# A change to a kernel

A Trainium2 kernel in Tile. Each change is traced through the code before it is run; then its result is given, and at the end why.

## The inputs

From the reference program:

~~~python
D_MODEL = 1024
BATCH = 1
SEQ = 512
DEPTH = 2
N_GROUPS = 4
GROUP_WIDTH = D_MODEL // N_GROUPS
D_MIX = N_GROUPS * GROUP_WIDTH
HEAD_DIM = 64
CHUNK = 64
EPS = 1e-6
MASK_VALUE = -1e30
MIN_POS = 1e-30
HA = GROUP_WIDTH // HEAD_DIM
DK_A = HEAD_DIM
DV_A = HEAD_DIM
HB = GROUP_WIDTH // HEAD_DIM
DK_B = HEAD_DIM // 2
DV_B = HEAD_DIM
GLA_GATE_RANK = 16
GLA_GATE_NORMALIZER = 16.0
HC = GROUP_WIDTH // HEAD_DIM
MLA_Q_RANK = 256
MLA_KV_RANK = 128
MLA_NOPE = 64
MLA_ROPE = 32
MLA_V = HEAD_DIM
ROPE_THETA = 10000.0
Q_BLOCK = 128
HD = GROUP_WIDTH // HEAD_DIM
DK_D = HEAD_DIM
DV_D = HEAD_DIM
GDN_CONV = 4
D_FF = 2816
FFN_CONV = 3
IN_SPLITS = (
    HA * DK_A, HA * DK_A, HA * DV_A, HA * DV_A,
    HB * DK_B, HB * DK_B, HB * DV_B, GLA_GATE_RANK, HB * DV_B,
    MLA_Q_RANK, MLA_KV_RANK, MLA_ROPE,
    HD * DK_D, HD * DK_D, HD * DV_D, HD, HD, HD * DV_D,
)
D_IN = sum(IN_SPLITS)
N_A_LAYERS = DEPTH // 2
N_B_LAYERS = DEPTH - N_A_LAYERS
MAIN_W = (3 * D_MODEL) // 4
def setup_inputs(seed=0):
    out = dict(first_inputs(seed))
    for name, value in second_inputs(seed + 1).items():
        if name != "x":
            out[name + "_2"] = value
    return out
def setup_inputs(seed=0):
    import zlib
    import numpy as np
    out = dict(_drawn_inputs(seed))
    spreads = {}
    factors = {'mla_q_norm_g': 2.733,
     'mem_2': 2.969,
     'a_norm_2': 8.0,
     'a_q_norm_2': 8.0,
     'a_k_norm_2': 8.0,
     'a_lambda_q1_2': 8.0,
     'a_lambda_k1_2': 6.183,
     'a_lambda_k2_2': 5.481,
     'a_subln_2': 8.0,
     'kv_norm_2': 8.0,
     'b_norm_2': 8.0,
     'mem_norm_2': 8.0,
     'mem_w_kv_2': 2.918,
     'mem_q_norm_2': 8.0,
     'mem_k_norm_2': 8.0}
    for name, (base, spread) in spreads.items():
        noise = np.random.default_rng([zlib.crc32(name.encode()), seed]).standard_normal(out[name].shape)
        drawn = base * np.exp(spread * noise) if base else spread * noise
        out[name] = jnp.asarray(drawn.astype(out[name].dtype))
    for name, factor in factors.items():
        out[name] = (out[name] * factor).astype(out[name].dtype)
    return out
~~~

## The kernel

This version passes the check below. Parts that the changes do not touch are left out, as marked.

~~~python
from contextlib import ExitStack
import collections
import heapq
import math
import numpy as np
import concourse.bass as bass
import concourse.tile as tile
from concourse import mybir
F32 = mybir.dt.float32
F32R = mybir.dt.float32r
U32 = mybir.dt.uint32
I32 = mybir.dt.int32
# ... lines 13 to 15 left out
PSUM = bass.MemoryType.PSUM
S = 512
D = 1024
NT = S // 128
# ... lines 20 to 25 left out
OFF = dict(aq=0, af=256, ai=512, ag=768, bq=1024, bk=1152, bv=1280, bc=1536, bg=1552,
           cq=1808, ckv=2064, ckr=2192, dq=2224, dk=2480, dv=2736, db=2992, da=2996, dz=3000)
LEVELS = (32, 16, 8, 4, 2, 1)
def shape_constants():
    p = np.arange(128)
    c = {}
    same = (p[:, None] // 64) == (p[None, :] // 64)
# ... lines 33 to 40 left out
    for m in LEVELS:
        lv.append(((r[:, None] // (2 * m)) == (i64[None, :] // (2 * m)))
                  & ((r[:, None] // m) % 2 == 0) & ((i64[None, :] // m) % 2 == 1))
    lv.append(r[:, None] == i64[None, :])
    c["lev"] = np.concatenate(lv, axis=1)
# ... lines 46 to 50 left out
    c["rst"] = np.broadcast_to((i64 != 0).reshape(1, 64), (128, 64))
# ... lines 52 to 60 left out
    c["inv2"] = np.broadcast_to(inv2.reshape(1, 8), (128, 8))
# ... lines 62 to 71 left out
_ROWS = [("mq", 4), ("mkv", 2), ("lb", 4), ("bgk", 2), ("hc", 6), ("f0", 66), ("g0", 24), ("pad", 20),
# ... lines 73 to 82 left out
def pack(I):
# ... lines 84 to 87 left out
    rows = {"mq": f("mla_q_norm_g"), "mkv": f("mla_kv_norm_g"), "lb": f("hgrn_lb_logits"), "bgk": f("gla_b_gk"),
            "hc": np.stack([np.concatenate([h, h]) for h in heads]), "pad": z(20), "pad2": z(38),
            "f0": f("ffn_conv_w")[0], "f1": f("ffn_conv_w")[1], "g0": f("gdn_conv_w")[0], "g1": f("gdn_conv_w")[1]}
    prow = np.concatenate([rows[k].reshape(-1, 128) for k, _ in _ROWS])
# ... lines 92 to 94 left out
    pbc = np.concatenate([bcs[k].reshape(-1) for k, _ in _BCS])
    w = f("w_in")
    wsm = np.concatenate([w[:, :, OFF[k]:OFF[k] + n] for k, n in (("bc", 16), ("db", 8), ("ckr", 32))], axis=2)
    return {"consts": CONST_ARR, "neg": NEG_ARR, "prow": np.ascontiguousarray(prow),
# ... lines 99 to 119 left out
def run(gen):
    for _ in gen:
# ... lines 122 to 129 left out
class Clocks:
# ... lines 131 to 134 left out
    def alloc(self, t, tag, bufs):
        name = t.tensor.name
        live = self.slots.setdefault(tag, [])
        at = 0.0
# ... lines 139 to 143 left out
        live.append(name)
# ... lines 145 to 168 left out
        at = 0.0 if e == "DMA" else self.T[e]
        after = lambda x: x[0] + (self.HOP if x[1] != e else 0.0)
# ... lines 171 to 189 left out
    ps, pn = dims[0]
# ... lines 191 to 212 left out
class Plan:
# ... lines 214 to 219 left out
    def mask(self, ap):
        key = (ap.tensor.name, ap.offset, tuple(ap.ap))
        if key not in self.masks:
            whole = ap.tensor.name not in self.tags or ap.tensor.name.startswith("ps")
            self.masks[key] = 1 if whole else _mask(ap)
        return self.masks[key]
    def add(self, eng, kind, fn, args, kw):
# ... lines 227 to 230 left out
        if "out" not in kw:
            op.outs.append(args[0])
# ... lines 233 to 235 left out
        preds, op.tiles, op.new = {}, [], []
        for wr, lst in ((False, op.ins), (True, op.outs)):
            for a in lst:
                nm = a.tensor.name
                if nm in self.tile_ops:
                    if not self.tile_ops[nm]:
                        op.new.append(nm)
                    if nm not in op.tiles:
                        op.tiles.append(nm)
                        self.tile_ops[nm].append(op.n)
                if nm in self.skip:
                    continue
                m = self.mask(a)
# ... lines 249 to 254 left out
                acc.append((op.n, m, wr))
        op.succs, op.soft = [], []
        for i in preds:
            self.ops[i].succs.append(op.n)
        for nm in op.tiles:
            i = self.tile_ops[nm][0]
            if i != op.n and i not in preds:
                preds[i] = None
                self.ops[i].soft.append(op.n)
        op.preds = list(preds)
        self.ops.append(op)
# ... lines 266 to 272 left out
        psum = any(a.tensor.name.startswith("ps") for a in op.ins)
# ... lines 274 to 312 left out
    def feasible(self):
        ops = self.ops
        used = dict.fromkeys((tag for tag, _ in self.tags.values()), 0)
# ... lines 316 to 319 left out
        while heap:
            op = ops[heapq.heappop(heap)]
            full = [self.tags[nm][0] for nm in op.new if used[self.tags[nm][0]] >= self.tags[nm][1]]
            if full:
                blocked.setdefault(full[0], []).append(op.n)
# ... lines 325 to 342 left out
    def order(self):
# ... lines 344 to 348 left out
        out, self.total, _ = self.simulate(rank, rank)
# ... lines 350 to 352 left out
    def simulate(self, rank, prio):
# ... lines 354 to 357 left out
        seq, load, free, first, done = {}, {}, {}, {}, {}
        left, tend, span = {}, {}, {}
        for nm, uses in self.tile_ops.items():
            left[nm], tend[nm] = len(uses), 0.0
            if uses:
                span[nm] = (rank[uses[0]], max(rank[n] for n in uses))
                seq.setdefault(self.tags[nm][0], []).append(nm)
        pos, bufs = {}, dict(self.tags.values())
        for tag, names in seq.items():
            names.sort(key=lambda nm: span[nm][0])
            free[tag] = [0.0] * bufs[tag]
            done[tag] = [False] * len(names)
            ends, load[tag], first[tag] = [], [], 0
            for k, nm in enumerate(names):
# ... lines 372 to 374 left out
                load[tag].append(len(ends))
        def can(nm):
            tag = self.tags[nm][0]
            ld, dn = load[tag], done[tag]
# ... lines 379 to 381 left out
        def take(nm):
            tag = self.tags[nm][0]
            heapq.heappop(free[tag])
            ld, dn, k = load[tag], done[tag], pos[nm]
# ... lines 386 to 391 left out
        def drop(nm, t):
            tag = self.tags[nm][0]
            heapq.heappush(free[tag], t)
            ld, dn, k = load[tag], done[tag], pos[nm]
# ... lines 396 to 407 left out
        at = [0.0] * len(ops)
        table, bw = None, 0.0
        cols, window, slow, boost, tiling = 0.0, 0, True, False, None
# ... lines 411 to 418 left out
        while len(out) < len(ops):
# ... lines 420 to 425 left out
            while later[e] and later[e][0][0] <= t:
                _, n = heapq.heappop(later[e])
# ... lines 428 to 433 left out
            while ready[e]:
# ... lines 435 to 445 left out
                if wait is not None:
                    if wait < math.inf:
                        heapq.heappush(later[e], (wait, n))
                    else:
                        blocked.setdefault(tag, []).append(n)
                    continue
                if e == "ACT" and op.func in self.TABLES and self.TABLES[op.func] != table and at[n] + self.PATIENCE > t:
                    skipped.append((p, n))
                    continue
                if boost and op.dense < 0.9 and e == "PE":
                    skipped.append((p, n))
# ... lines 457 to 477 left out
            if e == "PE":
# ... lines 479 to 483 left out
                recent.append((start + cost, self.columns(op)))
# ... lines 485 to 495 left out
            out.append(op)
# ... lines 497 to 530 left out
class Net:
    def __init__(self, ctx, tc, I, out, dbg=None, upto=None):
        self.tc, self.nc, self.I, self.out, self.dbg = tc, tc.nc, I, out, dbg
# ... lines 534 to 539 left out
        self.V, self.A, self.G = eng("DVE", nc.vector), eng("ACT", nc.scalar), eng("POOL", nc.gpsimd)
        self.PE, self.SP = eng("PE", nc.tensor), eng("DMA", nc.sync)
# ... lines 542 to 565 left out
    def when(self, *tiles):
        return max(self.clk.wrote[t.tensor.name][0] for t in tiles)
# ... lines 568 to 592 left out
    def p4(self, shape=(128, 1024), dt=F32, tag="w"):
        return self.new(self.pools[tag], self.bufs[tag], shape, dt, "p4" + tag, f"p4{tag}_")
# ... lines 595 to 603 left out
    def ps(self, tag, shape=(128, 512)):
        return self.new(self.pps[tag], {"A": 3, "S": 3, "D": 2}[tag], shape, F32, "ps" + tag, f"ps{tag}_")
    def dump(self, name, ap):
        if self.dbg is not None and name in self.dbg:
            self.SP.dma_start(out=self.dbg[name], in_=ap)
    def mm(self, out, lhsT, rhs, start=True, stop=True):
        self.PE.matmul(out, lhsT, rhs, start=start, stop=stop)
# ... lines 611 to 614 left out
    def tt(self, out, a, b, op, eng=None):
        (eng or self.V).tensor_tensor(out=out, in0=a, in1=b, op=op)
    def mul(self, out, a, b, eng=None):
        self.tt(out, a, b, ALU.mult, eng)
# ... lines 619 to 622 left out
    def ts(self, out, a, s1, op0, s2=None, op1=None, eng=None):
# ... lines 624 to 626 left out
        (eng or self.V).tensor_scalar(**kw)
    def stt(self, out, a, s, b, op0, op1):
        self.V.scalar_tensor_tensor(out=out, in0=a, scalar=s, in1=b, op0=op0, op1=op1)
    def act(self, out, in_, f, **k):
        self.A.activation(out, in_, f, **k)
    def rsum(self, out, in_, op=ALU.add):
        self.V.tensor_reduce(out=out, in_=in_, axis=AX.X, op=op)
    def rstd(self, ss, n, plus=EPS):
        w = ss.shape[1]
        ms = self.st([128, w])
        self.ts(ms, ss, 1.0 / n, ALU.mult, plus, ALU.add, self.G)
        r = self.st([128, w])
        self.G.tensor_tensor(out=r, in0=ms, in1=self.mhalf[:, 0:1].broadcast_to([128, w]), op=ALU.pow)
# ... lines 640 to 651 left out
    def split_twice(self, dst, lo, src, scale):
        for i in range(2):
            a, b = slice(i * 64, i * 64 + 64), slice(64 - i * 64, 128 - i * 64)
            sc = scale if isinstance(scale, float) else scale[a]
            self.G.memset(lo[b, i].bitcast(F32), 0.0)
            self.part(dst[a, i], lo[a, i], src[a], sc)
            self.V.tensor_copy(dst[b, i], dst[a, i])
# ... lines 659 to 663 left out
    def mm2(self, ps, a, b, more=False):
        self.mm(ps, a, b[0], True, False)
        self.mm(ps, a, b[1], False, not more)
# ... lines 667 to 685 left out
    def mm3(self, out, a, b, start, stop):
        self.mm(out, a[0], b[0], start, False)
        self.mm(out, a[0], b[1], False, False)
        self.mm(out, a[1], b[0], False, stop)
    def bcast_row(self, row, n, tag="w"):
# ... lines 691 to 700 left out
    def htiles(self, tag):
        return [[self.p4([128, 2, S], F32R, tag) for _ in range(KT // 2)] for _ in range(2)]
    def trans_split(self, xn, h, t):
        for g in range(2):
            ps = self.ps("S")
# ... lines 706 to 711 left out
    def next_norm(self, steps, grow, tag, tmp="w", gb=None, lag=2):
# ... lines 713 to 715 left out
        for t, _ in enumerate(steps):
            xn = self.p4(tag=tmp)
            self.xr.append(self.norm_tok(self.xt[t], gb, xn))
            xns.append(xn)
# ... lines 720 to 725 left out
    def hp(self, h, k, c0, c1):
        return h[0][k // 2][:, k % 2, c0:c1], h[1][k // 2][:, k % 2, c0:c1]
    def fm(self, h, w, M=128):
        ps = self.ps("A")
        for k in range(KT):
            self.mm3(ps[:M], (w[0][:, k, :], w[1][:, k, :]), self.hp(h, k, 0, S), k == 0, k == KT - 1)
        return ps
    def fm_first(self, h, ws, rest):
        pss = [self.ps("A") for _ in ws]
        for c in (0, S // 2):
            for ps, w in zip(pss, ws):
                for k in range(KT):
                    self.mm3(ps[:, c:c + S // 2], (w[0][:, k, :], w[1][:, k, :]), self.hp(h, k, c, c + S // 2),
# ... lines 739 to 741 left out
        return pss
    def project(self, items):
        for i, (_, make) in enumerate(items):
            views = next((v for v, _ in items[i + 1:] if v), [])
# ... lines 746 to 755 left out
    def i_tm(self, h, Wv, N, evac, nt=NT, get=None, last=None):
        get = get or self.hp
# ... lines 758 to 787 left out
    def setup(self):
        nc, I = self.nc, self.I
        cw = CONST_ARR.shape[1]
        cs = self.cst([128, cw], name="consts")
        self.K = {k: cs[:, o:o + w] for k, (o, w) in CONST_OFF.items()}
        self.ident = self.K["ident"]
        self.heads = {dk: self.K[f"hd{dk}"] for dk in (32, 64)}
        self.xt = [self.p4(tag="p") for _ in range(NT)]
# ... lines 796 to 801 left out
        for t in (2, 3):
            self.preload(first[t - 2], eng=self.G)
# ... lines 804 to 806 left out
        self.V.memset(self.mhalf, -0.5)
        self.cs = cs
    def setup1(self):
        I, cs = self.I, self.cs
        self.SP.dma_start(out=cs[:, 128:], in_=I["consts"][:, 128:])
        rw = self.p2([128, 2, 128])
        self.SP.dma_start(out=rw, in_=I["prow"].rearrange("(a p) c -> p a c", p=128))
        cols = self.cst([128, 256], name="cols")
        ps = self.ps("S")
# ... lines 816 to 837 left out
        self.h01 = self.cst([128, 2, 128])
        self.V.memset(self.h01, 0.0)
        self.V.memset(self.h01[0:64, 0, :], 1.0)
        self.V.memset(self.h01[64:128, 1, :], 1.0)
        self.nones = self.cst([128, 128], F32R)
        self.ts(self.nones, self.ident, 0.0, ALU.mult, -1.0, ALU.add)
        lo = ROW_OFF["lb"]
        L0, L1 = cols[:, lo:lo + 2], cols[:, lo + 2:lo + 4]
        self.hcol = cols[:, ROW_OFF["hc"]:ROW_OFF["hc"] + 6]
        for p0 in (0, 64):
            self.V.memset(self.hcol[p0:p0 + 16, 0:2], 1.0)
        m = self.st([128, 2])
        self.tt(m, L0, L1, ALU.max)
        e = self.st([128, 4])
        self.sub(e[:, 0:2], L0, m)
        self.sub(e[:, 2:4], L1, m)
        self.act(e, e, AF.Exp)
        s = self.st([128, 2])
        self.add(s, e[:, 0:2], e[:, 2:4])
        self.V.reciprocal(s, s)
        p = self.st([128, 4])
        self.mul(p[:, 0:2], e[:, 0:2], s)
        self.mul(p[:, 2:4], e[:, 2:4], s)
        self.lb = self.cst([128, 4])
        self.sub(self.lb[:, 0:2], p[:, 0:2], p[:, 0:2])
        c = self.st([128, 2])
        self.add(c, p[:, 0:2], p[:, 2:4])
        self.sub(self.lb[:, 2:4], c, p[:, 0:2])
        self.oml = self.cst([128, 4])
        self.ts(self.oml, self.lb, -1.0, ALU.mult, 1.0, ALU.add)
    def to_mixT(self, o, kt0, pst):
        for g in range(2):
            ps = self.ps(pst)
            for t in range(NT):
                self.tr(ps[:, t * 128:(t + 1) * 128], o[:, t, g * 128:(g + 1) * 128])
            mt = self.p4([128, 2, S], F32R)
            self.split(mt[:, 0, :], mt[:, 1, :], ps)
            self.mixT[kt0 + g] = mt
    def finish(self, o, gate, kt0, pst):
        sq = self.p4()
        self.act(sq, o, AF.Square)
        ss = self.st([128, 16])
        self.rsum(ss, sq.rearrange("p (a d) -> p a d", d=64))
        yield lambda: gate.get("done")
        r = self.rstd(ss, 64)
        self.mul(o, o, gate["gate"])
        yield self.when(r)
        ov = o.rearrange("p (a d) -> p a d", d=64)
        self.mul(ov, ov, r.unsqueeze(2).broadcast_to([128, 16, 64]))
        yield self.when(o)
        self.to_mixT(o.rearrange("p (t c) -> p t c", t=NT), kt0, pst)
    def cumulate(self, b):
        keep = self.p2()
        self.ts(keep.rearrange("p (c j) -> p c j", j=64), self.K["rst"].unsqueeze(1).broadcast_to([128, 8, 64]),
                1.0, ALU.mult, eng=self.G)
        for s in range(0, b.shape[1], S):
            self.V.tensor_tensor_scan(b[:, s:s + S], keep, b[:, s:s + S], 0.0, ALU.mult, ALU.add)
    def gate_done(self, T, f, g):
        self.act(T["gate"], T["gate"], f)
        gv = T["gate"].rearrange("p (a d) -> p a d", d=64)
        self.mul(gv, gv, g.unsqueeze(1).broadcast_to([128, 16, 64]), self.G)
        T["done"] = True
    def gla_core(self, q, k, b, v, dk, scale, out):
        W = q.shape[1]
        n2 = W // S
        hp = 128 // dk
        ns = NT * n2
        bv = lambda t, m: t.rearrange("p (x two m) -> p x two m", two=2, m=m)
        AT = self.p4()
        vv = v.rearrange("p (t h d) -> p t h d", t=NT, h=4)
        rows = lambda r: slice(r * dk, r * dk + dk)
        prow = lambda c: slice((c % 2) * 64, (c % 2) * 64 + 64)
        fcol = lambda j, c: slice(j * S + c * 64, j * S + c * 64 + 64)
        scol = lambda c, j: slice(((c // 2) * n2 + j) * 64, ((c // 2) * n2 + j) * 64 + 64)
        a3 = lambda t: t.rearrange("p (a d) -> p a d", d=64)
        big = lambda: self.p4() if n2 == 2 else self.p2()
        def decays(m):
            E = big()
            bb, ee = bv(b, m), bv(E, m)
            ref = bb[:, :, 0, m - 1:m].broadcast_to([128, W // (2 * m), m])
# ... lines 918 to 935 stand in the diff
        self.act(kd, kd, AF.Exp)
        self.mul(kd, kd, k)
        qk = big()
        self.mul(qk, q, k, self.G)
        el = self.st([128, nc8])
        self.act(el, b3[:, :, 63], AF.Exp)
        yield self.when(kd)
        kdt = self.p4([128, n2, NT, 128])
        for j in range(n2):
            ps = self.ps("S")
# ... lines 946 to 952 stand in the diff
            for j in range(n2):
                self.mm(ps[:, (t * n2 + j) * hp:(t * n2 + j + 1) * hp],
                        qk[:, j * S + t * 128:j * S + (t + 1) * 128], self.heads[dk])
        dg = self.st([128, 16])
        self.act(dg, ps[:, 0:16], AF.Copy)
        St = self.p4([128, 8, n2, 64])
        self.V.memset(St[:, 0], 0.0)
        us = [self.ps("S", [128, ns * 64]) for _ in range(2)]
        for c2 in range(4):
            for j in range(n2):
                for c in (2 * c2, 2 * c2 + 1):
                    for r in range(hp):
                        self.mm(us[c % 2][rows(r), scol(c, j)], kdt[prow(c), j, c // 2, r * dk:(r + 1) * dk],
                                vv[prow(c), c // 2, j * hp + r, :])
        for c in range(7):
            for j in range(n2):
                self.stt(St[:, c + 1, j, :], St[:, c, j, :], el[:, j * 8 + c:j * 8 + c + 1],
# ... lines 970 to 987 stand in the diff
                self.mul(E, E, q)
            yield self.when(E)
        o = self.p4()
        ov = o.rearrange("p (a r d) -> p r a d", r=hp, d=64)
        for r0 in range(0, hp, 2):
            pss = [self.ps("S", [128, ns * 64]) for _ in range(2)]
            for c2 in range(4):
                for j in range(n2):
                    for c in (2 * c2, 2 * c2 + 1):
                        for i in range(2):
                            self.mm(pss[i][prow(c), scol(c, j)], E[rows(r0 + i), fcol(j, c)], St[rows(r0 + i), c, j, :])
            for i in range(2):
                self.act(ov[:, r0 + i], a3(pss[i]), AF.Copy, scale=scale)
        for half in range(2):
            ps = self.ps("S")
            for c2 in range(half * 2, half * 2 + 2):
                for h in range(4):
                    for c in (2 * c2, 2 * c2 + 1):
                        a0 = (c2 * 4 + h) * 64
                        o0 = ((c2 - half * 2) * 4 + h) * 64
                        self.mm(ps[prow(c), o0:o0 + 64], AT[prow(c), a0:a0 + 64], vv[prow(c), c2, h, :])
            s = slice(half * 512, half * 512 + 512)
            self.stt(o[:, s], ps, scale, o[:, s], ALU.mult, ALU.add)
        out.append(o)
    def hgrn_items(self, l, W, h, T):
        def start():
            for k in "fkqvg":
                T[k] = self.p4(tag="p")
            T.update(b=T["f"], gate=T["g"])
        def forget(j):
            def evac(ps):
                s = slice(j * S, (j + 1) * S)
                self.act(T["f"][:, s], ps, AF.Sigmoid)
                self.act(T["k"][:, s], ps, AF.Sigmoid, scale=-1.0)
            return evac
        def decay():
            f, k = T["f"], T["k"]
            for j in range(2):
                s = slice(j * S, (j + 1) * S)
                lb, oml = self.lb[:, l * 2 + j:l * 2 + j + 1], self.oml[:, l * 2 + j:l * 2 + j + 1]
                self.ts(f[:, s], f[:, s], oml, ALU.mult, lb, ALU.add)
                self.ts(k[:, s], k[:, s], oml, ALU.mult)
            tiny = 2.0 ** -60
            f2 = self.p4()
            self.ts(f2, f, 1e-30, ALU.max, tiny, ALU.min)
            self.ts(f, f, tiny, ALU.max)
            self.act(f, f, AF.Ln)
            self.act(f2, f2, AF.Ln, scale=2.0 ** 60)
            self.add(f, f, f2)
            self.cumulate(f)
        c = lambda t: slice(t * 256, (t + 1) * 256)
        into = lambda key: lambda t, ps: self.act(T[key][:, c(t)], ps, AF.Copy)
        return [self.i_do(start)] + \
            [self.i_fm(h, self.cols(W, OFF["af"] + j * 128, 128), forget(j)) for j in range(2)] + \
            [self.i_do(decay)] + \
            [self.i_fm(h, self.cols(W, OFF["aq"] + j * 128, 128),
                       lambda ps, j=j: self.act(T["q"][:, j * S:(j + 1) * S], ps, AF.Silu)) for j in range(2)] + \
            [self.i_tm(h, self.cols(W, OFF["ai"], 256), 256, into("v")),
             self.i_do(lambda: [self.hgrn_core(l, T)])], \
            [self.i_tm(h, self.cols(W, OFF["ag"], 256), 256, into("g"),
                       last=lambda: self.gate_done(T, AF.Sigmoid, self.hg[l]))]
    def hgrn_core(self, l, T):
        out = []
        yield from self.gla_core(T["q"], T["k"], T["b"], T["v"], 64, 64 ** -0.5, out)
        self.dump(f"oa{l}", out[0])
        yield from self.finish(out[0], T, 0, "S")
    def gla_items(self, l, W, h, T):
        def start():
            T["qk"], T["v"], T["gate"] = (self.p4(tag="p") for _ in range(3))
            T.update(q=T["qk"][:, 0:512], k=T["qk"][:, 512:1024])
            b = T["b"] = self.p2()
            ps = self.ps("A")
            self.mm(ps, self.w2[:, l, :], self.sm[0:16, :])
            z = self.p2()
            self.ts(b, ps, self.col("bgk", l), ALU.add)
            self.act(z, b, AF.Abs)
            self.act(z, z, AF.Exp, scale=-1.0)
            self.act(z, z, AF.Ln, bias=1.0)
            self.stt(b, b, 0.0, z, ALU.min, ALU.subtract)
            self.ts(b, b, 1.0 / 16.0, ALU.mult)
# ... lines 1068 to 1070 left out
        return [self.i_do(start)] + \
            [self.i_fm(h, self.cols(W, OFF["b" + key], 128), lambda ps, key=key: self.act(T[key], ps, AF.Copy))
             for key in "qk"] + \
            [self.i_tm(h, self.cols(W, OFF["bv"], 256), 256, into("v")),
# ... lines 1075 to 1096 left out
    def rope_fm(self, ps, dst):
        t = self.p2()
        self.mul(t[64:96, :], ps[96:128, :], self.K["rope"][96:128, :])
        self.mul(dst[64:96, :], ps[64:96, :], self.K["rope"][64:96, :])
        self.add(dst[64:96, :], dst[64:96, :], t[64:96, :])
    def softmax(self, qT, kT, nk, scale, causal, s_out):
        ps = self.ps("S")
        if isinstance(kT, tuple):
            self.mm2(ps[:, :nk], qT, kT, causal)
        else:
            self.mm(ps[:, :nk], qT, kT, True, not causal)
        if causal:
            self.mm(ps[:, nk - 128:nk], self.identr, self.negc, False, True)
# ... lines 1110 to 1116 left out
        if s_out is None:
            self.V.reciprocal(s, s)
            self.ts(e[:, :nk], e[:, :nk], s[:, 0:1], ALU.mult)
        return e
    def evac(self, out, ps):
        if self.turn % 2:
            self.act(out, ps, AF.Copy)
        else:
            self.V.tensor_copy(out, ps)
        self.turn += 1
    def head_units(self, score, v, nk, done):
        units = []
        box = {}
        for hd in range(4):
            for t in range(NT):
                n = nk(t) // 128
                def second(e, hd=hd, t=t, n=n):
# ... lines 1134 to 1147 left out
                    for j in range(n):
                        q0 = first(j) * 128
                        for i in (1, 0):
                            a, b = box[i]
                            src = a[:, j, q0:S] if j < 2 else b[:, 128:384] if j == 2 else b[:, 384:512]
                            self.mm(po[i * 64:i * 64 + 64, q0:S], v(hd - 1 + i, j), src, j == 0, j == n - 1)
                    done(hd // 2, po)
                units.append((lambda hd=hd, t=t: score(hd, t), second))
        return units
    def pv(self, e, vs, out):
        n = len(vs)
        ps = self.ps("D")
# ... lines 1160 to 1163 left out
        for j in range(n):
            self.mm(out, eT[:, j * 128:(j + 1) * 128], vs[j], j == 0, j == n - 1)
    def pipe(self, units, depth=2):
        held = []
        for first, second in units:
            held.append((second, first()))
# ... lines 1170 to 1172 left out
            yield self.when(held[0][1]) if len(held) == depth else 0.0
        while held:
            sec, x = held.pop(0)
            sec(x)
            if held:
                yield self.when(held[0][1])
    def mla_items(self, l, W, h, T):
        def start():
            T["cn"] = [self.p4([128, 2, 384]) for _ in range(2)]
# ... lines 1182 to 1190 left out
    def mla_proj(self, l, T):
        I = self.I
        cn2 = T["cn"]
        cn = [cn2[t // 2][:, t % 2, :] for t in range(NT)]
        cT = [self.p4([128, 2, S], F32R) for _ in range(3)]
# ... lines 1196 to 1204 left out
        self.SP.dma_start(out=raw, in_=I["mla_w_ukv"][l].rearrange("p (h two d) -> p h two d", h=4, two=2))
        khi = self.new(self.pwh, 4, [128, 2, 4, 64], F32R, "wh", "wh")
        klo = self.new(self.pwl, 4, [128, 2, 4, 64], F32R, "wl", "wl")
        rv = raw.rearrange("p h two d -> p two h d")
        self.A.copy(khi, rv)
        self.sub(klo, rv, khi.bitcast(F32))
        yield self.when(cn2[1])
        for j in range(3):
            ps = self.ps("S")
# ... lines 1214 to 1217 left out
        yield self.when(*cT)
        cpart = lambda j, c0=0, c1=S: (cT[j][:, 0, c0:c1], cT[j][:, 1, c0:c1])
        q2, k2 = ([self.p4([128, 2, S], tag="w") for _ in range(2)] for _ in range(2))
# ... lines 1221 to 1230 left out
        wk = [w.rearrange("p two h d -> p two (h d)") for w in (khi, klo)]
        for pr in range(2):
            ps = self.ps("A")
            self.mm3(ps, [w[:, 0, pr * 128:(pr + 1) * 128] for w in wk], cpart(2), True, True)
            for i in range(2):
                kt = kT[pr * 2 + i]
                self.act(kt[0:64, :], ps[i * 64:i * 64 + 64, :], AF.Copy)
                self.G.tensor_copy(kt[64:96, :], self.kr[64:96, :])
# ... lines 1239 to 1244 left out
    def mla_core(self, l, T):
# ... lines 1246 to 1249 left out
        def done(pr, ps):
# ... lines 1251 to 1253 left out
        yield from self.pipe(self.head_units(score, lambda hd, j: v[:, j * 256 + hd * 64:j * 256 + hd * 64 + 64],
                                             lambda t: (t + 1) * 128, done))
    def gdn_views(self, l, W):
        return [self.cols(W, OFF["dq"] + c * 128, 128) for c in range(6)]
    def gdn_items(self, l, W, h, rest, T):
        outs = []
        views = self.gdn_views(l, W)
        def conv(c, ps):
            if c % 2 == 0:
                outs.append(self.p4(tag="p"))
# ... lines 1264 to 1269 left out
        def first():
            ws = [self.wload(v) for v in views[:2]] + [self.small_w(l)]
            pss = self.fm_first(h, ws, rest)
            for c in range(2):
                conv(c, pss[c])
            self.small_done(pss[2])
# ... lines 1276 to 1298 left out
    def gdn(self, l, qkv, T0):
        K = self.K
        qT, kraw, vraw = qkv
        bc16 = lambda a: a.unsqueeze(2).broadcast_to([128, 16, 64])
        v3 = lambda t: t.rearrange("p (a d) -> p a d", d=64)
        ps = self.ps("D")
# ... lines 1305 to 1312 left out
        self.V.reciprocal(beta, beta)
        self.ts(nbeta, beta, -1.0, ALU.mult)
        self.add(g, ba[:, :, 4:8], self.dtb[l].unsqueeze(1).broadcast_to([128, NT, 4]))
# ... lines 1316 to 1321 left out
        self.stt(g, g, -1.0, ea.unsqueeze(1).broadcast_to([128, NT, 4]), ALU.mult, ALU.mult)
# ... lines 1323 to 1325 left out
        ps = self.ps("D")
        for i, w in enumerate((K["le"], K["gt"], self.h01[:, 0, :], self.h01[:, 1, :])):
            self.mm(ps[:, i * 16:(i + 1) * 16], w, gf)
# ... lines 1329 to 1344 left out
        sta = lambda a: a.rearrange("p (a s) -> p s a", s=2).unsqueeze(3).broadcast_to([128, 2, 8, 64])
        m64 = lambda key: K[key].unsqueeze(1).broadcast_to([128, 16, 64])
        m4 = lambda key: K[key].unsqueeze(1).unsqueeze(1).broadcast_to([128, 2, 8, 64])
        self.mul(v4(gm), m4("gt64"), sta(gf), self.G)
        yield self.when(gm)
        for half in range(2):
            s = slice(half * 512, half * 512 + 512)
            ps = self.ps("D")
            self.mm(ps, K["le"], gm[:, s])
            self.act(lm[:, s], ps, AF.Exp)
        self.mul(v4(sq), m4("gt64"), sta(nbetaf), self.G)
        yield self.when(rk)
        self.mul(v3(k), v3(k), bc16(rk))
        yield self.when(k)
# ... lines 1359 to 1361 left out
        yield self.when(kT, lm)
# ... lines 1363 to 1370 left out
        def batch(fn, evac, rows_by_head=False):
            for part in ((0, 1),) if rows_by_head else ((0,), (1,)):
                pss = {half: self.ps("D") for half in part}
                for c2 in range(4):
                    for h2 in range(2):
                        for c in (2 * c2, 2 * c2 + 1):
                            for half in part:
                                h = half + 2 * h2
                                s = slot(h, c)
                                fn(pss[half][prs(c), s.start - half * 512:s.stop - half * 512], h, c)
                for half in part:
                    evac(pss[half], slice(half * 512, half * 512 + 512))
        batch(lambda o, h, c: self.mm(o, kT[hr(h), fc(h, c)], kT[hr(h), fc(h, c)]),
# ... lines 1384 to 1393 left out
        self.V.memset(Tb, 0.0)
        self.V.memset(Tb[:, 0:256:17], 1.0)
        self.mul(v4(gm), m4("le64"), sta(gf), self.G)
        self.mul(v3(q), v3(q), bc16(eb))
        yield self.when(gm)
        for half in range(2):
            s = slice(half * 512, half * 512 + 512)
            ps = self.ps("D")
            self.mm(ps, K["gt"], gm[:, s])
            self.act(lmT[:, s], ps, AF.Exp)
        self.mul(v3(lmT), v3(lmT), m64("le64"))
        yield self.when(q)
        batch(lambda o, h, c: self.mm(o, kT[hr(h), fc(h, c)], qT[hr(h), fc(h, c)]),
# ... lines 1407 to 1411 left out
        self.mul(v3(v), v3(v), bc16(betaf), self.G)
        yield self.when(Nb)
        N4 = Nb.rearrange("p (i j) -> p i j", j=16)
        T4 = Tb.rearrange("p (i j) -> p i j", j=16)
        for i in range(1, 16):
            tv = tmp[:, :i * i].rearrange("p (c j) -> p c j", j=i)
            self.mul(tv, N4[:, i:i + 1, 0:i].broadcast_to([128, i, i]),
                     T4[:, 0:i, 0:i].rearrange("p j c -> p c j"))
            self.rsum(T4[:, i, 0:i], tv)
        self.V.tensor_copy(Tt.rearrange("p (c i) -> p c i", c=16), T4.rearrange("p i c -> p c i"))
        T, P = self.p4(), self.p4()
        self.V.memset(T, 0.0)
        self.V.memset(P, 0.0)
# ... lines 1425 to 1435 left out
        yield self.when(Ns, P)
        batch(lambda o, h, c: self.mm(o, Ns[prs(c), slot(h, c)], P[prs(c), slot(h, c)]),
              lambda ps, s: self.act(Y[:, s], ps, AF.Copy))
        yield self.when(Y)
        batch(lambda o, h, c: self.mm(o, T[prs(c), slot(h, c)], Y[prs(c), slot(h, c)]),
              lambda ps, s: self.add(P[:, s], ps, P[:, s]))
        batch(lambda o, h, c: self.mm(o, Y[prs(c), slot(h, c)], T[prs(c), slot(h, c)]),
              lambda ps, s: self.add(T[:, s], ps, T[:, s]))
        yield self.when(T, P)
        Y = self.p2([128, 16, 32])
        quarter = lambda t, p0, h, c, x0: t[(c % 2) * 64 + p0:(c % 2) * 64 + p0 + 32, slot(h, c).start + x0:slot(h, c).start + x0 + 32]
        def corner(fn, out):
            ps = self.ps("D", [128, 16, 32])
            for c2 in range(4):
                for h in range(4):
                    for c in (2 * c2, 2 * c2 + 1):
# ... lines 1452 to 1454 left out
        corner(lambda o, h, c: self.mm(o, quarter(N, 32, h, c, 0), quarter(P, 32, h, c, 32)), Y)
        corner(lambda o, h, c: self.mm(o, quarter(T, 0, h, c, 0), Y[(c % 2) * 64:(c % 2) * 64 + 32, slot(h, c).start // 64]),
# ... lines 1457 to 1460 left out
        self.mul(v3(kbe), v3(k), bc16(sc), self.G)
        self.mul(v3(k), v3(k), bc16(er))
        kd = k
        yield self.when(P, v)
        batch(lambda o, h, c: self.mm(o, P[prs(c), slot(h, c)], v[prs(c), tslot(h, c)]),
# ... lines 1466 to 1468 left out
        pss = [self.ps("D") for _ in range(2)]
        for c2 in range(4):
            for h2 in range(2):
                for c in (2 * c2, 2 * c2 + 1):
                    for h in (2 * h2, 2 * h2 + 1):
                        o0 = (c2 * 2 + h2) * 64
                        self.mm(pss[c % 2][hr(h), o0:o0 + 64], kbe[prs(c), tslot(h, c)], P[prs(c), slot(h, c)])
        for par in range(2):
            self.act(wv[:, par], pss[par].rearrange("p (t x) -> p t x", t=NT), AF.Copy, scale=-1.0)
        vn, Sa = u, self.p4([128, 8, 2, 64])
        self.V.memset(Sa[:, 0], 0.0)
        yield self.when(wT, u)
        for c in range(8):
            pss = [self.ps("D", [128, 128]) for _ in range(2)]
            for h in range(4):
                self.mm(pss[h % 2][prs(c), (h // 2) * 64:(h // 2) * 64 + 64], wT[hr(h), wslot(h, c)],
                        Sa[hr(h), c, h // 2, :])
            for s_ in range(2):
                z = slice(slot(s_, c).start, slot(s_, c).start + 128)
                self.add(vn[prs(c), z], pss[s_][prs(c), :], u[prs(c), z])
            if c == 7:
                break
            yield self.when(vn)
            ps = self.ps("D", [128, 128])
            for h in range(4):
                self.mm(ps[hr(h), (h // 2) * 64:(h // 2) * 64 + 64], kd[prs(c), tslot(h, c)], vn[prs(c), slot(h, c)])
# ... lines 1495 to 1498 left out
            yield self.when(Sa)
# ... lines 1500 to 1503 left out
        self.ts(rq8, rq, 64 ** -0.5, ALU.mult, eng=self.G)
        batch(lambda ps, h, c: self.mm(ps, qeT[hr(h), fc(h, c)], Sa[hr(h), c, h // 2, :]),
              lambda ps, s: self.act(o4[:, s.start // 512], ps.rearrange("p (a d) -> p a d", d=64), AF.Copy), True)
        yield self.when(vn)
        batch(lambda ps, h, c: self.mm(ps, aT[prs(c), slot(h, c)], vn[prs(c), slot(h, c)]),
# ... lines 1509 to 1513 left out
    def load_x(self, gate, tag):
        xs = []
        for t in range(NT):
            x = self.p4(tag=tag)
            self.V.tensor_copy(x[:, 0:1], gate[:, t:t + 1])
            self.SP.dma_start(out=x, in_=self.xd[t])
            xs.append(x)
# ... lines 1521 to 1525 left out
    def residual_norm(self, t, ps2, gb, tag):
# ... lines 1527 to 1531 left out
        self.ts(m0, ss[:, 0:1], 1.0 / D, ALU.mult, EPS, ALU.add, self.G)
# ... lines 1533 to 1540 left out
    def out_part(self, W, lhs, order, c):
        views = [self.out_rows(W, k0, c) for k0 in order]
        def gen():
            ws = [self.wload(v) for v in views]
            self.ahead()
            for t in range(NT):
                ps = self.ps("A")
                for n, w in enumerate(ws):
# ... lines 1549 to 1555 left out
    def out_proj(self, W, lhs, order, done, first, second, then):
# ... lines 1557 to 1565 left out
        for i, v in enumerate(views[:-1]):
            w = self.wload(v)
            n = i % len(order)
            if i >= len(order) and n >= late:
                hold.append((n, w))
# ... lines 1571 to 1577 left out
        for t in range(NT):
# ... lines 1579 to 1582 left out
            if t == NT - 1:
                self.preload(*then, eng=self.G)
            done(t, [ps0[t], ps1[t]])
            yield t
    def ffn_views(self, l):
        I = self.I
        return [self.cols(I[k][l], f * 128, 128) for f in range(NF) for k in ("ffn_w_gate", "ffn_w_up")]
    def ffn(self, l, h, rest, then):
        I = self.I
# ... lines 1592 to 1602 left out
        for f in range(NF):
# ... lines 1604 to 1613 left out
            acts.append(a)
# ... lines 1615 to 1619 left out
    def layer1(self, l, steps):
        I = self.I
        W = I["w_in"][l]
# ... lines 1623 to 1646 left out
    def setup2(self):
        nc, I = self.nc, self.I
# ... lines 1649 to 1664 left out
        self.V.tensor_copy(pf, pi_)
        n32 = lambda: self.st([128, NT * 8])
        a = n32()
        self.mul(a.rearrange("p (t i) -> p t i", t=NT), pf.unsqueeze(2).broadcast_to([128, NT, 8]),
                 self.K["inv2"].unsqueeze(1).broadcast_to([128, NT, 8]))
# ... lines 1670 to 1715 left out
        for i, tab in enumerate((cos2, sin2)):
            for t in range(NT):
                self.mul(self.rot[:, i, t].rearrange("p w (b d) -> p w b d", b=2), g4,
                         tab[:, t * 8:(t + 1) * 8].unsqueeze(1).unsqueeze(1).broadcast_to([128, 2, 2, 8]), self.G)
    def mem_h(self, l, h):
        I = self.I
        gb = self.bcast_row(I["mem_norm_2"][l], D)
        h.extend([self.p4([128, 4, 256], F32R) for _ in range(2)] for _ in range(2))
        for t in range(2):
# ... lines 1725 to 1728 left out
            yield self.when(xn)
            for g in range(2):
                ps = self.ps("S")
# ... lines 1732 to 1735 left out
    def mem_items(self, l):
# ... lines 1737 to 1741 left out
        def keys(t, ps):
# ... lines 1743 to 1748 left out
            self.mul(h3(kt), h3(ps), r.unsqueeze(2).broadcast_to([128, 4, 64]))
# ... lines 1750 to 1768 left out
        ps = self.ps("S")
# ... lines 1770 to 1776 left out
    def mem_q_tok(self, t, src, qn):
# ... lines 1778 to 1783 left out
        self.mul(h3(d), h3(src), r.unsqueeze(2).broadcast_to([128, 4, 64]))
    def mem_qT(self, l, qn):
        qT = [self.p4([128, 2, S], F32R) for _ in range(2)]
        for pr in range(2):
            ps = self.ps("S")
# ... lines 1789 to 1792 left out
    def mem_units(self, qT, kv, done):
# ... lines 1794 to 1798 left out
        return self.head_units(score, lambda hd, j: kv[2][:, j * 256 + hd * 64:j * 256 + hd * 64 + 64],
                               lambda t: 256, done)
    def mem_gates(self, h, W, c0, gm):
        def evac(ps):
            gm.append(self.p2())
            self.act(gm[-1], ps, AF.Silu)
        return [self.i_fm(h, self.cols(W, c0 + i * 128, 128), evac) for i in range(2)]
    def mem_out(self, gm, y, tag):
        def done(pr, ps):
# ... lines 1808 to 1810 left out
        return done
    def a_views(self):
        return [self.cols(self.I["a_w_in_2"][0], 3 * 512, 256)[:, k:k + 4] for k in (0, 4)]
    def layer_a(self, steps):
        I = self.I
        W = I["a_w_in_2"][0]
# ... lines 1817 to 1825 left out
        def qk_items(p, out, tag):
            q2 = []
            def evac(part):
                def f(t, ps):
                    if part == 0 and t % 2 == 0:
                        q2.append(self.p4([128, 2, 8, 64]))
# ... lines 1832 to 1836 left out
            def rotate(t, q):
# ... lines 1838 to 1842 left out
                self.mul(q, q, r.unsqueeze(2).broadcast_to([128, 8, 64]))
                qr = q.rearrange("p (w h) d -> p w h d", w=2)[:, :, :, 0:16]
                tc, ts = self.p2([128, 2, 4, 16]), self.p2([128, 2, 4, 16])
                tb = lambda i: self.rot[:, i, t].unsqueeze(2).broadcast_to([128, 2, 4, 16])
                self.mul(tc, qr, tb(0))
                self.mul(ts, qr, tb(1))
                self.sub(qr[:, :, :, 0:8], tc[:, :, :, 0:8], ts[:, :, :, 8:16], self.G)
                self.add(qr[:, :, :, 8:16], tc[:, :, :, 8:16], ts[:, :, :, 0:8], self.G)
# ... lines 1851 to 1853 left out
        def turn(q2, out, tag):
            yield self.when(*q2)
            qkT = [[self.p4([128, 2, S], F32R, tag) for _ in range(2)] for _ in range(2)]
            low = [self.p4([128, 2, S], F32R, tag) for _ in range(2)]
            for s_ in range(4):
                ps = self.ps("S")
# ... lines 1860 to 1868 left out
        on = []
        def attn(p, qkT):
            units = []
            on.append(self.p4([128, NT, 2, 128]))
            for t in range(NT):
                nk = (t + 1) * 128
                box = {}
                for i in range(2):
                    hd = 2 * p + i
                    def first(t=t, nk=nk, i=i):
# ... lines 1879 to 1882 left out
                        self.V.reciprocal(s, s)
# ... lines 1884 to 1888 left out
                    def second(e, t=t, i=i, hd=hd, box=box):
# ... lines 1890 to 1895 left out
                        if i == 1:
# ... lines 1897 to 1902 left out
                            self.mul(dst, po3, r.unsqueeze(2).broadcast_to([128, 2, 128]))
                    units.append((first, second))
            yield from self.pipe(units, 1)
        def mem_query():
# ... lines 1907 to 1909 left out
            yield self.when(qn)
            qmT.extend(self.mem_qT(0, qn))
        gate, gm, y = [], [], [None] * 8
        def gates(g):
            def evac(t, ps):
                if t == 0:
                    gate.append(self.p4([128, NT, 256]))
                self.act(gate[g][:, t, :], ps, AF.Copy)
            def last():
                self.act(gate[g], gate[g], AF.Silu)
                gv = gate[g].rearrange("p t (h d) -> p (t h) d", d=128)
                self.mul(gv, gv, self.sub8.unsqueeze(1).broadcast_to([128, 8, 128]), self.G)
            return self.i_tm(h, self.cols(W, 2560 + g * 256, 256), 256, evac, last=last)
        def outputs(q):
            self.mul(gate[q], gate[q], on[q].rearrange("p t h d -> p t (h d)"))
            yield self.when(gate[q])
            for k in range(2):
                y[q * 2 + k] = self.emit_y(gate[q][:, :, k * 128:(k + 1) * 128], "p")
        qk = [[] for _ in range(3)]
# ... lines 1929 to 1959 left out
        ps = self.ps("S")
# ... lines 1961 to 1975 left out
    def layer_b(self, steps):
        I = self.I
# ... lines 1978 to 1983 left out
        v = [self.p4([128, 2, 512]) for _ in range(2)]
        v2 = self.p4([128, NT, 256])
        kv, qmT, gm = [], [], []
        def keys(n):
            def evac(ps):
                kT.append(self.p4([128, 2, S], F32R))
# ... lines 1990 to 1994 left out
        def second_norm():
            for t in range(NT):
                xn = self.p4()
                self.norm_tok(xt[t], gb2, xn, self.xr[t])
                yield self.when(xn)
                self.trans_split(xn, h2, t)
        def qg_items(pr):
            T = []
            def query(ps):
                T.append((self.p4([128, 2, S], F32R), self.p4([128, 2, S], F32R)))
                self.split_twice(*T[0], ps, 64 ** -0.5)
            def gate(ps):
                T.append(self.p2())
# ... lines 2008 to 2012 left out
        def pair_units(pr, box):
            units = []
            (q, ql), gt = qg[pr]
            for n in (2 * pr, 2 * pr + 1):
# ... lines 2017 to 2019 left out
                for kb in (3, 2, 1, 0):
                    N = S - kb * 128
                    def first(kb=kb, N=N, rr=rr, hb=hb, i=i):
# ... lines 2023 to 2031 left out
                        ps = self.ps("S")
                        key = kT[pr][:, i, kb * 128:kb * 128 + 128]
                        self.mm2(ps[:, :N], key, (q[:, i, kb * 128:S], ql[:, i, kb * 128:S]), True)
                        self.mm(ps[:, :128], self.identr, self.negs, False, True)
# ... lines 2036 to 2042 left out
                        self.ts(hi, l[:, :N], 1.0, ALU.mult, eng=self.G)
                        self.sub(lo, l[:, :N], hi.bitcast(F32))
                        return lo
                    def second(_, kb=kb, N=N, hb=hb, n=n):
# ... lines 2047 to 2049 left out
                        for a, (w, c0, j) in enumerate(mms):
                            for i in range(2):
                                self.mm(p2[:, c0:N], w, ls[j][:, i, :], a + i == 0, a == len(mms) - 1 and i == 1)
# ... lines 2053 to 2059 left out
                        for k_ in range(NT):
                            for m in (n, n - 1):
                                vb = (v[k_ // 2][:, k_ % 2, m * 64:(m + 1) * 64] if m < 8
                                      else v2[:, k_, (m - 8) * 64:(m - 7) * 64])
                                self.mm(po[m % 2 * 64:m % 2 * 64 + 64, k_ * 128:S], vb, box[m % 2][k_],
# ... lines 2065 to 2068 left out
                    units.append((first, second))
            return units
        def mem_query():
            qn = []
            def evac(t, ps):
                if t == 0:
                    qn.append(self.p4())
                self.mem_q_tok(t, ps, qn[0])
            def turn():
                yield self.when(qn[0])
# ... lines 2079 to 2084 left out
        def core():
            for pr in (0, 1, 2, 6, 3, 4, 5):
# ... lines 2087 to 2090 left out
                started.append(pr)
# ... lines 2092 to 2121 left out
def body(tc, I, out, dbg=None, upto=None):
# ... lines 2123 to 2144 left out
~~~

## The check

Each version is built for the chip and then run in the instruction-level simulator with its race detector on. The run must end, and the outputs must be finite and agree with the reference within bounds. A version can fail by a data race, a semaphore race, a deadlock, NaN or inf, wrong values, a read of memory that it has not written, or a refusal by the build. The simulator fills memory that was never written with NaN and refuses most reads of bytes that still belong to an earlier tile. Tile gives a tile its slot at its first write; tiles of one tag take their slots in the order in which the code first writes them, while other ready work may be reordered; a deadlock over slots is found when the kernel is built. The race detector takes semaphore waits and drains, with what follows from them, as order. Queue order serves between TensorE's matmuls and transposes, except in the row-tile case below; on another engine it does not order a compute instruction's write after an earlier compute instruction's read, whatever the distance. It also counts as data races, when nothing orders them, two engines on one PSUM bank and 32-partition quadrant, reads included; two matmuls from different row tiles of one tiling mode into one bank and quadrant; and two Pool instructions in which different Q7 cores both read or both write the same 16 partitions, the cores being counted from each operand's start partition. A wait on an engine's compute instruction covers its earlier compute instructions. Most reads of SBUF or PSUM bytes last written under another tensor's name are refused, padding included.

## Change 1, to the kernel above

~~~diff
--- before.py
+++ after.py
@@ -918,18 +918,10 @@
             self.sub(ee[:, :, 0, :], ref, bb[:, :, 0, :])
             self.sub(ee[:, :, 1, :], bb[:, :, 1, :], ref)
             self.act(E, E, AF.Exp)
-            self.mul(ee[:, :, 0, :], ee[:, :, 0, :], bv(k, m)[:, :, 0, :])
-            Q = Qs[len(done) % 2]
-            done.append(m)
-            g = lambda t: t.rearrange("p (g x two m) -> p g x two m", two=2, m=m, g=nc8)
-            for r in range(hp):
-                self.mul(Q[rows(r), :, r, :].rearrange("p g (x m) -> p g x m", m=m), g(E)[rows(r), :, :, 1, :],
-                         g(q)[rows(r), :, :, 1, :])
-            return E, Q
+            for i, f in enumerate((k, q)):
+                self.mul(ee[:, :, i, :], ee[:, :, i, :], bv(f, m)[:, :, i, :])
+            return E
         nc8 = n2 * 8
-        Qs, done = [self.p4([128, nc8, hp, 32]) for _ in range(2)], []
-        for Q in Qs:
-            self.G.memset(Q, 0.0)
         kd = big()
         b3 = b.rearrange("p (c j) -> p c j", j=64)
         self.sub(kd.rearrange("p (c j) -> p c j", j=64), b3[:, :, 63:64].broadcast_to([128, nc8, 64]), b3)
@@ -946,7 +938,7 @@
             for t in range(NT):
                 self.tr(ps[:, t * 128:(t + 1) * 128], kd[:, j * S + t * 128:j * S + (t + 1) * 128])
             self.act(kdt[:, j].rearrange("p t c -> p (t c)"), ps, AF.Copy)
-        E, Q = decays(LEVELS[0])
+        E = decays(LEVELS[0])
         yield self.when(kdt, qk)
         ps = self.ps("S")
         for t in range(NT):
@@ -970,18 +962,23 @@
                          us[c % 2][:, scol(c, j)], ALU.mult, ALU.add)
         diag = self.K["lev"][:, 6 * 64:7 * 64].unsqueeze(1).broadcast_to([128, 16, 64])
         self.mul(a3(AT), diag, dg.unsqueeze(2).broadcast_to([128, 16, 64]), self.G)
-        yield self.when(E, Q)
+        yield self.when(E)
         for li, m in enumerate(LEVELS):
-            ps = self.ps("S")
-            for c in range(8):
-                for j in range(n2):
-                    o0 = ((c // 2) * n2 + j) * hp * 32
-                    self.mm(ps[prow(c), o0:o0 + hp * 32], E[:, fcol(j, c)], Q[:, j * 8 + c].rearrange("p r q -> p (r q)"))
-            up = lambda t: t.rearrange("p (a x two m) -> p a x two m", two=2, m=m, x=32 // m)[:, :, :, 1, :]
-            mask = up(self.K["lev"][:, li * 64:(li + 1) * 64].bitcast(U32)).broadcast_to([128, 16, 32 // m, m])
-            self.V.copy_predicated(up(AT), mask, ps.rearrange("p (a x m) -> p a x m", m=m, x=32 // m))
+            pss = [self.ps("S", [128, 256]) for _ in range(2)]
+            for r0 in range(0, hp, 2):
+                for c2 in range(4):
+                    for j in range(n2):
+                        for c in (2 * c2, 2 * c2 + 1):
+                            for i in range(2):
+                                x0 = (c2 * 2 + j + r0 // 2) * 32
+                                e = E[rows(r0 + i), fcol(j, c)]
+                                self.mm(pss[i][prow(c), x0:x0 + 32].rearrange("p (x m) -> p x m", m=m), e, bv(e, m)[:, :, 1, :])
+            for i in range(2):
+                up = lambda t, n: t.rearrange("p (a i x two m) -> p i a x two m", two=2, m=m, x=32 // m, i=n)[:, i % n, :, :, 1, :]
+                mask = up(self.K["lev"][:, li * 64:(li + 1) * 64].bitcast(U32), 1).broadcast_to([128, 8, 32 // m, m])
+                self.V.copy_predicated(up(AT, 2), mask, pss[i].rearrange("p (a x m) -> p a x m", m=m, x=32 // m))
             if li + 1 < len(LEVELS):
-                E, Q = decays(LEVELS[li + 1])
+                E = decays(LEVELS[li + 1])
             else:
                 E = big()
                 self.act(E, b, AF.Exp)
~~~

### Trace

1. The hunks.
- Hunk 1, `decays(m)`: the multiply of half 0 by `k` and the per-head writes into `Q` are replaced by two in-place multiplies on `E`, half 0 by `k` and half 1 by `q`. The tiles `Qs` (tag "w"), their Pool memsets and the list `done` go.
- Hunk 2: `E, Q = decays(LEVELS[0])` becomes `E = ...`.
- Hunk 3: each level takes two PSUM tiles `pss` of `[128, 256]` (tag "psS", 3 slots) in place of one `[128, 512]`. The matmuls contract over `rows(r0 + i)` only, with both operands from `E`. Two `copy_predicated` replace one. The `yield` no longer names `Q`.

2. Shapes. HGRN has W=1024, n2=2, dk=64, hp=2. GLA has W=512 (`T["qk"][:, 0:512]`), n2=1, and four heads on 128 partitions give dk=32, hp=4; the call itself is left out.

3. Does `E` hold the right factors? After the two `sub` lines and `Exp`, half 0 of each block of 2m holds exp(ref − b) and half 1 holds exp(b − ref). The new loop gives half 0 × k and half 1 × q. The old `Q[rows(r), g, r, :]` held half 1 of `E` times half 1 of `q`, in (x, m) order, 32 values per chunk, with zeros on the other heads' rows. The new `bv(e, m)[:, :, 1, :]` on a 64-column chunk has x = 32/m blocks of m, in the same order with the same values. Both halves of `E` are written by the `sub` lines before any read.

4. Does the changed half 1 of lhsT matter? Output row p is chunk position p. Rows in odd halves were exp·exp·q products before and are now q·exp·exp·q. The mask `lev` requires `(r // m) % 2 == 0`, so odd rows are never copied into `AT`. b is a running sum of logarithms of values at most 1, so both exponents are at most 0 and these discarded rows stay finite. Even rows give the sum over one head's dk rows of k·exp(ref − b_r)·exp(b_i − ref)·q. The old full contraction with zero padding gave the same sum.

5. Column index `x0 = (c2 * 2 + j + r0 // 2) * 32`.
- HGRN (r0=0): c2=0, j=0 gives 0; c2=0, j=1 gives 32; c2=2, j=1 gives 160; c2=3, j=1 gives 224, ending at 256.
- GLA (j=0): r0=0 gives 0, 64, 128, 192; r0=2 gives 32, 96, 160, 224.
- c = 2c2 writes partitions 0–63 and c = 2c2+1 writes 64–127.
All 8 blocks × 128 partitions of each `pss[i]` are written once before the copies, so no unwritten PSUM is read.

6. Destination in `AT`. `up(AT, 2)` splits 1024 columns as a·2·(32/m)·2·m = a·128, so a=8 and the 64-wide block index is a·2+i. The consumer reads `a0 = (c2 * 4 + h) * 64`. For HGRN, a·2+i = c2·4 + j·2 + i, so h = j·hp + i, matching `vv[..., j * hp + r, :]`. For GLA, a·2+i = c2·4 + r0 + i, so h = r0+i, the head on `rows(r0 + i)`. Both agree. The mask `up(lev, 1)` has a=1 and index `i % 1 = 0`, giving [128, 1, 32/m, m], broadcast to [128, 8, 32/m, m]. All three operands have three free dimensions of equal size, start at partition 0, and only `pss[i]` is in PSUM. `AT` is fully written earlier by the `diag` multiply.

7. Written-bits. Every matmul has `start=True, stop=True`. The Trainium skill, "PSUM — Partial Sum Buffer", states that such a matmul clears the bits of its bank and quadrants but leaves the data. Nothing accumulates, so earlier blocks keep their values.

8. Operand legality. lhsT is [dk, 64], rhs [dk, 32/m, m], output [64, 32/m, m], all float32. lhsT and rhs are slices of one `e`, so they start on the same partition: 0 or 64 for HGRN; 0, 32, 64 or 96 for GLA. The Trainium skill, "TensorE: Matmul & The Clock Gate", allows tile positions 0/32/64/96 when they match the operands' start partitions. Outputs start at 0 or 64. At m=1 the rhs steps 2 elements, 32 times, along the partition, which is an element step in a later dimension.

9. Do two row tiles write one bank and quadrant? The old matmuls used all 128 rows, so the question is new.
- HGRN: `pss[0]` receives only rows 0–63 and `pss[1]` only rows 64–127. The two tiles are live together, each padded to its own bank. One row tile per bank, so there is no conflict.
- GLA, r0=0: `pss[0]` gets rows 0–31 and `pss[1]` rows 32–63.
- GLA, r0=2: `pss` is allocated above `for r0 in range(0, hp, 2)`, so the same tiles are used again. `pss[0]` gets rows 64–95 and `pss[1]` rows 96–127.
`pss[0]` partitions 0–63 is thus written at columns 0–31 by row tile 0 and at columns 32–63 by row tile 64. This is one bank, quadrants 0 and 1, in the same 32-row, 64-column tiling mode.

10. Does anything order those writes? In the passing loop below, `pss = [...]` stands inside `for r0`, so each pair of heads has fresh tiles; the new loop lacks that. All 32 matmuls of a GLA level depend on the one `E`, and the copies follow both r0 trips, so no other engine's instruction lies between them. The same PSUM page states that different row tiles cannot access one bank at the same time and that software must synchronise them. It also states that a different address in the same bank and quadrant still collides. Tile gives two TensorE instructions queue order only, and the check excludes queue order across row tiles. Any reordering by `Plan` still leaves both row tiles in the bank with no wait tied to it. The race is present at the first GLA level, m=32.

11. Slots. Each level holds two "psS" tiles out of three. `us` is released after the `stt` chain, which reads `St`, `el` and `us` and needs nothing from the levels. `pss` is released by the copies, which need only `AT`, the mask and the matmuls. No cycle forms in the printed lines; how other generators share "psS" is partly left out. Removing `Qs` lowers the demand on tag "w".

12. Removed waits and neighbours. The waits on the Pool memsets go with `Qs`, whose last reader is gone. The new VectorE multiplies follow the ScalarE `Exp` on `E`, and the two copies write interleaved blocks of `AT`; Tile tracks these through the tile accesses. Each level's `E` is a fresh `big()` tile.

13. Forecast. Values, indices, coverage, legality and slots close in steps 3 to 8, 11 and 12, and HGRN closes in step 9. The build should accept the kernel. In GLA (hp=4), row tiles 0 and 64 share the bank of `pss[0]`, and row tiles 32 and 96 share that of `pss[1]`, with only queue order between them. The race detector is expected to report a PSUM bank conflict at the first GLA level.

Verdict before the run: it fails with a data race (chance of passing: 10 in 100).

### Result

The version failed with a data race.

~~~text
PsumBankConflict: PSUM bank conflict (core 0): PE WRITE(psS_318_413) and the earlier PE WRITE(psS_318_413) both use PSUM bank 5, partitions 0-31, and nothing orders them: the earlier instruction is PE instruction #1451 and engine PE is only synchronized with PE instructions through #1410. PSUM collision: two Tensor Engine matmuls from different row tiles (stationary operands at SBUF partitions 0 and 64, tiling mode 32x64) write the same PSUM bank quadrant (partitions 0-63 and 0-63) without ordering. The PE array runs different row tiles of one tiling mode concurrently; on trn2 this is NRT error 1004 (PSUM_COLLISION) at 4 or more fp32 columns per matmul and silently wrong sums at 1-2 columns.
Prior Instruction I-5576 :  PE Matmult out=[dt.float32@psS_318_413_set+192:[[256, 64], [1, 32]]] in=[dt.float32@p2_293_388_set+416:[[512, 32], [1, 32]], dt.float32@p2_293_388_set+384:[[512, 32], [1, 64]]] start_tensor_calc=True stop_tensor_calc=True tile_size=(32, 64) tile_position=(0, 0) 
Current Instruction I-5580 :  PE Matmult out=[dt.float32@psS_318_413_set+32:[[256, 64], [1, 32]]] in=[dt.float32@p2_293_388_set+32800:[[512, 32], [1, 32]], dt.float32@p2_293_388_set+32768:[[512, 32], [1, 64]]] start_tensor_calc=True stop_tensor_calc=True tile_size=(32, 64) tile_position=(64, 0) 
~~~

## Trying a fix

Steps 9 and 10 found this fault. I-5576 is trip `r0=0`, chunk 6: row tile 0, column 192 of psS_318_413. I-5580 is trip `r0=2`, chunk 0: row tile 64, column 32 of that tile. A repair has to give each head pair fresh PSUM tiles, evacuated within its trip.

~~~diff
--- before.py
+++ after.py
@@ -965,17 +965,17 @@
         yield self.when(E)
         for li, m in enumerate(LEVELS):
-            pss = [self.ps("S", [128, 256]) for _ in range(2)]
             for r0 in range(0, hp, 2):
+                pss = [self.ps("S", [128, ns * 32]) for _ in range(2)]
                 for c2 in range(4):
                     for j in range(n2):
                         for c in (2 * c2, 2 * c2 + 1):
                             for i in range(2):
-                                x0 = (c2 * 2 + j + r0 // 2) * 32
+                                x0 = (c2 * n2 + j) * 32
                                 e = E[rows(r0 + i), fcol(j, c)]
                                 self.mm(pss[i][prow(c), x0:x0 + 32].rearrange("p (x m) -> p x m", m=m), e, bv(e, m)[:, :, 1, :])
-            for i in range(2):
-                up = lambda t, n: t.rearrange("p (a i x two m) -> p i a x two m", two=2, m=m, x=32 // m, i=n)[:, i % n, :, :, 1, :]
-                mask = up(self.K["lev"][:, li * 64:(li + 1) * 64].bitcast(U32), 1).broadcast_to([128, 8, 32 // m, m])
-                self.V.copy_predicated(up(AT, 2), mask, pss[i].rearrange("p (a x m) -> p a x m", m=m, x=32 // m))
+                for i in range(2):
+                    up = lambda t, n: t.rearrange("p (a i x two m) -> p i a x two m", two=2, m=m, x=32 // m, i=n)[:, (r0 + i) % n, :, :, 1, :]
+                    mask = up(self.K["lev"][:, li * 64:(li + 1) * 64].bitcast(U32), 1).broadcast_to([128, ns, 32 // m, m])
+                    self.V.copy_predicated(up(AT, hp), mask, pss[i].rearrange("p (a x m) -> p a x m", m=m, x=32 // m))
             if li + 1 < len(LEVELS):
                 E = decays(LEVELS[li + 1])
~~~

Each PSUM tile now takes one row tile, and a reused slot waits for its copy. GLA gets `ns` = 4 blocks per tile, columns 0 to 127, copied to head `r0 + i` of each group of four; HGRN keeps its indices. At most two "psS" tiles of a trip are live, as in the output loop below. The risks are slot order against other generators, partly left out, and a fault in the later levels that the first stop hid; both look small. Chance of passing: 86 in 100.

The patched version passed the check.

The run confirms that the repaired kernel builds and passes with the race detector on, all six GLA levels included; it was not run on a chip. The patch cures the fault: each PSUM tile takes one row tile. Fresh tiles are one way and not, as written above, what a repair has to give: the same two tiles, copied out before the second trip writes them, would also be ordered, by the wait for the copies (not run). GLA gives up filling two tiles per level with one pair of copies: it now uses four tiles of half the width and four copies, and with three "psS" slots the fourth tile waits for an earlier slot to be released. HGRN keeps one trip.

## Why change 1 failed

The rule is that queue order does not serve between matmuls of different row tiles of one tiling mode in one bank and quadrant, disjoint columns included; the check states it. Before the change, every level matmul contracted over all 128 rows, so there was one row tile. The Trainium skill, "PSUM — Partial Sum Buffer", reports error 1004 on trn2 at 4 or more fp32 columns, so a chip is exposed too (not run).

The trace in hindsight. Steps 9 and 10 decided it. The message confirms the tiling mode and the first level, m=32. It names the block at columns 192–223 as the earlier write; step 9's columns 0–31 were another block of the same row tile. Step 2 inferred dk=32 and hp=4 without the left-out call, and the message confirms 32 rows. Step 11 rested on partly left-out sharing of "psS"; neither build reported a deadlock. The conflict of row tiles 32 and 96 in `pss[1]` is unreported, and the patched version removes it.

To carry over. When a change turns full-height matmuls into matmuls over partition slices, list for each PSUM tile the start partitions of all stationary operands that write it, for every value of the head width. A tile allocated outside the loop that moves the row slice collects several row tiles in one bank, and where they are of one tiling mode and their outputs share a quadrant with nothing but queue order between them that is a race, even with disjoint columns.
